# A change to a kernel

A Trainium2 kernel in raw Bass. Each change is traced through the code before it is run; then its result is given, and at the end why.

## The inputs

From the reference program:

~~~python
D_MODEL = 2048
BATCH = 1
SEQ = 256
DEPTH = 1
DEC_BATCH = 8
DEC_SEQ = 4
PAST_LEN = 2048
PAGE_SIZE = 128
RW_HEAD = 64
RW_WIDTH = D_MODEL // 2
RW_HEADS = RW_WIDTH // RW_HEAD
RW_DECAY_RANK = 64
RW_ICLR_RANK = 64
RW_COLS = 3 * RW_WIDTH + RW_DECAY_RANK + RW_ICLR_RANK
RW_SPLITS = (RW_WIDTH, 2 * RW_WIDTH, 3 * RW_WIDTH, 3 * RW_WIDTH + RW_DECAY_RANK)
GN_EPS = 64e-5
ML_HEADS = 4
ML_V_WIDTH = D_MODEL // 2
ML_QK_WIDTH = ML_V_WIDTH // 2
ML_DV = ML_V_WIDTH // ML_HEADS
ML_DQK = ML_QK_WIDTH // ML_HEADS
ML_CHUNK = 64
ML_COLS = 2 * ML_QK_WIDTH + 2 * ML_V_WIDTH + 2 * ML_HEADS
ML_SPLITS = (ML_QK_WIDTH, 2 * ML_QK_WIDTH, 2 * ML_QK_WIDTH + ML_V_WIDTH,
             2 * ML_QK_WIDTH + 2 * ML_V_WIDTH, 2 * ML_QK_WIDTH + 2 * ML_V_WIDTH + ML_HEADS)
POOL_WIDTH = D_MODEL // 2
POOL_WINDOWS = (2, 4, 8, 16)
POOL_GROUPS = len(POOL_WINDOWS)
POOL_GW = POOL_WIDTH // POOL_GROUPS
POOL_BUF = max(POOL_WINDOWS) - 1
N_BRANCH = 3
GATE_COLS = N_BRANCH * D_MODEL
~~~

The reference program's inputs, by name, type and shape:

~~~text
x_prompt: float32 [1, 256, 2048]
x_sample: float32 [8, 4, 2048]
cache_mem_k: float32 [1, 8, 256, 4, 128]
cache_mem_v: float32 [1, 8, 256, 4, 128]
state_rwkv_s: float32 [1, 8, 16, 64, 64]
state_rwkv_shift: float32 [1, 8, 3200]
state_mlstm_c: float32 [1, 8, 4, 128, 256]
state_mlstm_n: float32 [1, 8, 4, 128]
state_mlstm_m: float32 [1, 8, 4]
state_pool: float32 [1, 8, 15, 1024]
mem_prompt: float32 [1, 256, 2048]
g_mix: float32 [1, 2048]
w_in: float32 [1, 2048, 13448]
rw_mu: float32 [1, 3200]
rw_w0: float32 [1, 1024]
rw_w2: float32 [1, 64, 1024]
rw_a0: float32 [1, 1024]
rw_a2: float32 [1, 64, 1024]
rw_k_k: float32 [1, 1024]
rw_k_a: float32 [1, 1024]
rw_r_k: float32 [1, 1024]
rw_gn_w: float32 [1, 1024]
rw_gn_b: float32 [1, 1024]
ml_b_i: float32 [1, 4]
ml_b_f: float32 [1, 4]
ml_gn_w: float32 [1, 1024]
pool_w: float32 [1, 4, 256, 256]
pool_scale: float32 [1, 1024]
w_up_rwkv: float32 [1, 1024, 2048]
w_up_mlstm: float32 [1, 1024, 2048]
w_up_pool: float32 [1, 1024, 2048]
w_out: float32 [1, 2048, 2048]
g_xa: float32 [1, 2048]
g_mem: float32 [1, 2048]
xa_wq: float32 [1, 2048, 512]
xa_wk: float32 [1, 2048, 512]
xa_wv: float32 [1, 2048, 512]
xa_wo: float32 [1, 512, 2048]
g_moe: float32 [1, 2048]
moe_wr1: float32 [1, 2048, 4]
moe_br1: float32 [1, 4]
moe_wr2: float32 [1, 2048, 32]
moe_br2: float32 [1, 32]
moe_wg: float32 [1, 32, 2048, 256]
moe_wu: float32 [1, 32, 2048, 256]
moe_wd: float32 [1, 32, 256, 2048]
g_final: float32 [2048]
~~~

## The kernel

This version passes the check below. Parts that the changes do not touch are left out, as marked.

~~~python
from contextlib import ExitStack
import numpy as np
import concourse.bass as bass
from concourse import mybir
F32 = mybir.dt.float32
F32R = mybir.dt.float32r
ALU = mybir.AluOpType
ACT = mybir.ActivationFunctionType
AX = mybir.AxisListType
P = 128
D = 2048
KD = D // P
NPR = 256
NB, NL = 8, 4
NSM = NB * NL
T = NPR + NSM
HALF = D // 2
KH = HALF // P
RWT = 25
XW = 1 + NPR + NB * (1 + NL)
MLH, DQK, DV = 4, 128, 256
# ... lines 22 to 25 left out
MEM = 256
XH = 4
# ... lines 28 to 34 left out
LEVELS = (1, 2, 4, 8, 16, 32, 64)
BLK = 32
NBLK = P // BLK
NIN = 5
def constants():
# ... lines 40 to 43 left out
    c["lt_le"] = np.concatenate([s < t, s <= t], 1)
    level = {m: (s // (2 * m) == t // (2 * m)) & (s // m < t // m) for m in LEVELS}
    c["ident_c"] = (s % BLK == t[:, :BLK])
    c["level_c"] = np.concatenate([np.tile(level[m][:BLK, :BLK], (NBLK, 1)) for m in LEVELS if m < BLK], 1)
# ... lines 48 to 57 stand in the diff
    c["run_rw"] = np.tile(~(first_ml | (col == P)), (P, 1))
    c["run_ml"] = np.tile(~first_ml, (P, 1))
    c["restart"] = np.tile(np.where(first_ml, -1e30, 0.0), (P, 1))
    c["head_row"] = (s == (np.arange(MLH * P) // P)[None, :])
# ... lines 62 to 64 left out
    at, o = {}, 0
    for n, a in c.items():
        at[n] = (o, o + a.shape[1])
        o += a.shape[1]
    return np.concatenate([a.astype(np.float32) for a in c.values()], 1), at
CONST, CONST_AT = constants()
# ... lines 71 to 77 left out
class Steps:
    def __init__(self, ctx, nc, name, steps):
        self.sem = ctx.enter_context(nc.semaphore(name))
        self.steps = list(steps)
        assert len(set(self.steps)) == len(self.steps)
        self.place = {s: n + 1 for n, s in enumerate(self.steps)}
        self.n = len(self.steps)
        self.next = 0
        self.lap = 0
    def at(self, step, i=0):
        return (i + self.lap) * self.n + self.place[step]
    def done(self, ins, step):
        assert self.steps[self.next % self.n] == step, (step, self.steps[self.next % self.n])
        self.next += 1
        ins.then_inc(self.sem, 1)
    def left_out(self, eng, step, i, count=1):
        assert self.steps[self.next % self.n] == step
        eng.wait_ge(self.sem, self.at(step, i) - 1)
        self.next += count
        eng.sem_inc(self.sem, count)
NPAST = RWT * NB + KH * NB * BUF
def program(nc, A, O):
    with ExitStack() as ctx:
        at = {}
        def sb(name, shape, c=ctx):
            at[name] = -(-nc.sbuf_base // 32) * 32
            return c.enter_context(nc.sbuf_tensor(name, shape, F32))
# ... lines 105 to 108 left out
        def sem(name, c=ctx):
            return c.enter_context(nc.semaphore(name))
        const = sb("const", [P, CONST.shape[1]])
# ... lines 112 to 115 left out
        ps = ctx.enter_context(nc.psum_tensor("ps", [P, 8, 512], F32))
        def K(name, rows=P, a=0, b=None, base=0):
            lo, hi = CONST_AT[name]
            return const[base:base + rows, lo + a:(hi if b is None else lo + b)]
# ... lines 120 to 149 left out
def stage_front(nc, ctx0, A, O, env):
    ring, xn, mrg, ps, const, param, K, par, rwx, o_ml, o_pool, rounded, placed = (
        env[k] for k in "ring xn mrg ps const param K par rwx o_ml o_pool rounded placed".split())
    with ExitStack() as ctx:
        sem = lambda n: ctx.enter_context(nc.semaphore(n))
        H = range(MLH)
# ... lines 156 to 170 left out
        vt = placed("vt", [P, 3, 1024], "front", 4608)
# ... lines 172 to 176 left out
        mean = [placed(f"mean{h}", [P, T], "front", 7680 + T * j) for h, j in enumerate((0, 5, 1, 6))]
# ... lines 178 to 191 left out
        loaded, past, constants_in, small_in, pool_w = (sem(f"f_{n}") for n in "loaded past const small poolw".split())
# ... lines 193 to 195 left out
        squares, rooted, summed, variance, inverse = (sem(f"f_{n}") for n in "squares rooted summed var inverse".split())
# ... lines 197 to 204 left out
        pe_steps, dve_steps, act_steps, pool_steps = ["fg", "gt"] + heads("pool") + turned, [], [], []
# ... lines 206 to 218 left out
        g_ = Steps(ctx, nc, "f_pool", pool_steps + ["pout", "ktm0", "ktm1", "gain", "y0", "o0", "ktm2", "y1", "o1", "ktm3", "y2", "o2", "y3"])
# ... lines 220 to 240 left out
        def _(sp):
# ... lines 242 to 264 left out
            sp.dma_start(const[:, :], A["const"][:, :]).then_inc(constants_in, 16)
# ... lines 266 to 300 left out
        def _(pe):
            mm, ident = nc.tensor.matmul, K("ident")
            def tile(t):
                if t:
                    pe.wait_ge(w_high, t + 1)
                if t >= POOL_TILES:
                    pe.wait_ge(evac, t - 1 if t >= POOL_TILES + 2 else bank(t) + 1)
                o = ps[:, bank(t), 0:T]
                for k in range(KD):
                    if t == 0:
                        pe.wait_ge(*((first_high, k // 4 + 1) if k < 12 else (w_high, 1)))
                        pe.wait_ge(x_high, k + 1)
                        pe.wait_ge(x_rest, k + 1)
                    mm(o, high[:, t % 2, k, :], x_h[:, k, :], start=(k == 0), stop=False)
                    ins = mm(o, high[:, t % 2, k, :], x_l[:, k, :], start=False, stop=False)
                ins.then_inc(high_used, 1)
                pe.wait_ge(w_low, t + 1)
                for k in range(KD):
                    ins = mm(o, w_rest[:, t % SLOTS, k, :], x_h[:, k, :], start=False, stop=(k == KD - 1))
                ins.then_inc(tile_done, 1)
# ... lines 321 to 455 left out
        def _(act):
# ... lines 457 to 497 left out
            for n in range(4):
                act.wait_ge(x_in[n], 16)
                for k in range(4 * n, 4 * n + 4):
                    fn(x_h[:, k, :], x[:, k, :], ACT.Copy, scale=par("g_mix", k)).then_inc(x_high, 1)
# ... lines 502 to 563 left out
        def _(dve):
            ts, tt, stt = nc.vector.tensor_scalar, nc.vector.tensor_tensor, nc.vector.scalar_tensor_tensor
            def rest(t):
                dve.wait_ge(w_high, t + 1)
                tt(w_rest[:, t % SLOTS, :, :], raw[:, t % SLOTS, :, :], high[:, t % 2, :, :], ALU.subtract).then_inc(w_low, 1)
            def evacuate(t):
# ... lines 570 to 572 left out
                scale = DQK ** -0.5 if K0 <= t < V0 else 1.0
                for o, lo, hi, by_seq in outputs(t):
                    n = 8 if t == GIF else P
                    src, by = ps[0:n, bank(t), lo:hi], rstd[0:n, lo:hi]
                    if by_seq:
                        src, by = bl(src), bl(by)
# ... lines 579 to 672 left out
            for k in range(KD):
                dve.wait_ge(x_high, k + 1)
                stt(out=x_l[:, k, :], in0=x[:, k, :], scalar=par("g_mix", k), in1=x_h[:, k, :], op0=ALU.mult,
                    op1=ALU.subtract).then_inc(x_rest, 1)
# ... lines 677 to 724 left out
        def _(pool):
# ... lines 726 to 738 left out
            for h in H:
                src = poolx[:, 2 * h:2 * h + 2, :]
                for i in range(h + 1):
# ... lines 742 to 748 left out
                    src = o
# ... lines 750 to 757 left out
                pool.wait_ge(g_.sem, g_.at(f"mean{h}"))
# ... lines 759 to 800 left out
def stage_rwkv(nc, ctx0, A, O, env):
    ring, xn, mrg, ps, const, param, K, par, rwx, o_ml, o_pool, rounded, placed = (
        env[k] for k in "ring xn mrg ps const param K par rwx o_ml o_pool rounded placed".split())
    with ExitStack() as ctx:
        sem = lambda n: ctx.enter_context(nc.semaphore(n))
        sb = lambda n, s: ctx.enter_context(nc.sbuf_tensor(n, s, F32))
        H = range(2)
        f = sb("f", [P, 11, T])
        r, k, v_, kk, sg, csm, a_, er, ek, ekap, rkk = (f[:, j, :] for j in range(11))
        kr, kb = sb("kr", [P, 2, T]), sb("kb", [P, 2, T])
        dx = sb("dx", [P, XW])
        wa = sb("wa", [P, P])
        tok = sb("tok", [P, 3, 3 * P])
        xm = sb("xm", [P, NIN, 4, BLK])
        bc = sb("bc", [P, 4, BLK])
# ... lines 816 to 828 stand in the diff
        lora, rstd = rwx[:, RWT - 1, 0:T], env["rstd"]
        whole = ring[:, :, :].rearrange("p s n -> p (s n)")
# ... lines 831 to 836 left out
        kkm = scratch[:, 0:1024].rearrange("p (h c x t) -> p h c x t", h=2, c=2, x=2)
        bbm = scratch[:, 1024:2048].rearrange("p (h c x t) -> p h c x t", h=2, c=2, x=2)
# ... lines 839 to 849 left out
        wa_in, st_in, st_out, stp_out = sem("w_wa"), sem("w_stin"), sem("w_stout"), sem("w_stp")
        pe_steps = ["U00", "z", "a", "ss", "H00", "G00", "U01", "H01", "G01", "tr0", "tr1", "tr2"]
# ... lines 852 to 858 stand in the diff
        dve_steps += [f"bk{x}{h}" for x in H for h in H] + ["bc", "x0", "xt", "t0", "sk0", "sk1", "wm0", "w0"]
        dve_steps += ["ub1", "wm1", "w1", "t1", "su0", "st0", "ub2", "l10", "t2", "dx_k", "us_k", "ub3", "kkr", "t3", "su1", "dx_r", "ub4",
                      "us_r", "t4", "ua", "s10", "t5", "u5", "u6", "m10", "l11"]
        dve_steps += ["s0", "s1a", "s1", "ds", "dsp", "ysum", "s11", "d", "m11", "ve", "grec", "y", "bon", "o"]
        v = Steps(ctx, nc, "w_dve", dve_steps)
        act_steps = ["h00", "kksq", "tz", "ta", "root", "h01", "ek", "er", "ekap", "ec", "G00", "G01", "tr0", "tr1", "tr2", "h10"]
# ... lines 865 to 871 stand in the diff
        carrier = sem("w_carrier")
        block = ctx.enter_context(nc.Block())
        N = KH
        def settled(eng):
            eng.sem_inc(carrier, 1)
        def tile(t, i):
            return t[bass.ds(i, 1), :, :].rearrange("o p n -> (o p) n")
        @block.sync
        def _(sp):
            def load_gate(name, i):
                n = ("00", "01", "10", "11").index(name)
                settled(sp)
                src = A["w_g1"][bass.ds(i, 1), n, :, :].rearrange("o p n -> (o p) n")
                sp.dma_start(raw[:, n % 2, :, :].rearrange("p k n -> p (k n)"), src).then_inc(gate_slots[n % 2], 16)
            def load_up(name, i):
                n = ("00", "01", "10", "11").index(name)
                settled(sp)
                src = A["w_u1"][bass.ds(i, 1), n, :, :].rearrange("o p n -> (o p) n")
                sp.dma_start(w_up[:, n % 2, :, :].rearrange("p k n -> p (k n)"), src).then_inc(up_slots[n % 2], 16)
# ... lines 891 to 894 left out
            def load_small(i):
                settled(sp)
                sp.dma_start(wa[:, :], tile(A["w_lora"], i)).then_inc(wa_in, 16)
                sp.dma_start(sts[:, :, :], A["rw_s"][bass.ds(i, 1), :, :, :].rearrange("o p b v -> (o p) b v")).then_inc(st_in, 16)
            def store(i):
                sp.wait_ge(v.sem, v.at("s1", i))
                settled(sp)
                sp.dma_start(tile(O["rw_p"], i), st1[:, :]).then_inc(stp_out, 16)
                sp.wait_ge(v.sem, v.at("dsp", i))
                settled(sp)
                sp.dma_start(O["rw_s"][bass.ds(i, 1), :, :, :].rearrange("o p b v -> (o p) b v"), sts[:, :, :]).then_inc(st_out, 16)
# ... lines 906 to 909 left out
            with sp.Fori(0, N - 1) as i:
# ... lines 911 to 915 left out
                sp.wait_ge(q.sem, q.at("G11", i))
# ... lines 917 to 920 left out
            sp.wait_ge(q.sem, q.at("H11", N - 1))
            sp.dma_start(ring[:, GATE_SLOT[0], :], A["w_gate"][0, :, :]).then_inc(env["merge_slots"][GATE_SLOT[0]], 16)
            store(N - 1)
            sp.wait_ge(q.sem, q.at("G11", N - 1))
# ... lines 925 to 930 left out
        def _(pe):
            mm, ident = nc.tensor.matmul, K("ident")
            pe.sem_inc(q.sem, q.n)
            with pe.Fori(0, N) as i:
                def filler(name, lo, hi):
                    kind, d, b = name[0], int(name[1]), int(name[2])
                    if kind == "U":
                        if lo == 0:
                            pe.wait_ge(up_slots[b], i * 32 + 16 * d + 16)
                            pe.wait_ge(v.sem, v.at(f"m1{b}", i - 1) if d == 0 else v.at(("wm0", "su1")[b], i))
                        for t in range(lo, hi):
                            src = (o_ml, o_pool)[b]
                            ins = mm(ps[:, (1, 7)[b], 0:T], w_up[:, b, t, :], src[:, t, :], start=(t == 0), stop=(t == KH - 1))
                        if hi == KH:
                            q.done(ins, name)
                        return
                    o = ps[:, 6 if name == "G01" else 0, 0:T]
                    if lo == 0:
                        pe.wait_ge(a.sem, a.at("h" + name[1:], i))
                        if name == "G00":
                            pe.wait_ge(xl_in, KD)
                            pe.wait_ge(v.sem, v.at("s11", i - 1))
                        elif name == "G01":
                            pe.wait_ge(a.sem, a.at("ys", i - 1))
                        else:
                            pe.wait_ge(v.sem, v.at({"G10": "s00", "G11": "s10"}[name], i))
                    for t in range(lo, hi):
                        k = t // 2 if t < 2 * KD else t - 2 * KD
                        if t < 2 * KD:
                            ins = mm(o, high[:, k, :], low(k) if t % 2 else x_h[:, k, :], start=(t == 0), stop=False)
                            if t == 2 * KD - 1:
                                q.done(ins, "H" + name[1:])
                            continue
                        if k == 0:
                            pe.wait_ge(v.sem, v.at("l" + name[1:], i))
                        ins = mm(o, w_rest[:, b, k, :], x_h[:, k, :], start=False, stop=(k == KD - 1))
                    if hi == 3 * KD:
                        q.done(ins, name)
                hs = lambda h: slice(64 * h, 64 * h + 64)
# ... lines 970 to 980 left out
                filler("G01", 0, 48)
                pe.wait_ge(v.sem, v.at("kt", i))
                for c in range(3):
                    n = P if c < 2 else NSM
# ... lines 985 to 990 stand in the diff
                    for h in H:
                        b = 3 + 2 * x + h
# ... lines 993 to 1000 left out
                for h in H:
                    if h == 0:
                        pe.wait_ge(a.sem, a.at("tr2", i))
                    else:
# ... lines 1005 to 1021 stand in the diff
                    settled(pe)
                    for j in range(4):
# ... lines 1024 to 1034 left out
                        for j in range(4):
                            ins = mm(ps[block_(n), 3 + j, 0:BLK], uc[block_(j), n, :], zc[block_(j), n, :], start=True, stop=True)
                    q.done(ins, f"t{l}")
# ... lines 1038 to 1044 stand in the diff
                filler("G10", 12, 22)
# ... lines 1046 to 1052 stand in the diff
                back(2)
                pe.wait_ge(g_.sem, g_.at("sx1", i))
                pe.wait_ge(v.sem, v.at("st0", i))
                sample("sz1", lambda h: sxm[:, 1, h, :], lambda h: st_[:, h, :])
# ... lines 1057 to 1060 left out
                pe.wait_ge(a.sem, a.at("sz1", i))
# ... lines 1062 to 1098 left out
                filler("U11", 6, 8)
                vt = lambda c, h, n=P: tok[0:n, c, 64 * h:64 * h + 64]
                pe.wait_ge(v.sem, v.at("su1", i))
                for h in H:
# ... lines 1103 to 1110 stand in the diff
                pe.wait_ge(a.sem, a.at("gs", i))
                pe.wait_ge(v.sem, v.at("u6", i))
                for h in H:
# ... lines 1114 to 1160 stand in the diff
                    mm(o, tok[:, 1, P + 64 * h:P + 64 * h + 64], vt(1, h), start=True, stop=False)
# ... lines 1162 to 1171 stand in the diff
                q.done(mm(ps[:, 3, 0:T], K("heads"), sg, start=True, stop=True), "mean")
                q.done(mm(ps[:, 4, 0:T], K("heads"), rkk, start=True, stop=True), "bonus")
                pe.wait_ge(v.sem, v.at("s1", i))
# ... lines 1175 to 1177 left out
        def _(act):
# ... lines 1179 to 1185 left out
            with act.Fori(0, N) as i:
                def split(name, lo=0, hi=KD):
                    n = order.index(name)
                    if lo == 0:
                        act.wait_ge(gate_slots[n % 2], i * 32 + 16 * (n // 2) + 16)
                        act.wait_ge(q.sem, q.at("H" + order[n - 1], i if n else i - 1))
# ... lines 1192 to 1213 left out
                a.done(fn(ekap, csm, ACT.Exp, scale=-ALPHA), "ekap")
                a.done(fn(ec[:, :], cen[:, :], ACT.Exp, scale=-ALPHA), "ec")
                tanh("00")
                tanh("01")
# ... lines 1218 to 1224 stand in the diff
                    if l > 1:
                        act.wait_ge(q.sem, q.at(f"t{l - 1}", i))
# ... lines 1227 to 1233 stand in the diff
                        split("11", 8, 16)
                act.wait_ge(v.sem, v.at("t4", i))
# ... lines 1236 to 1245 left out
                a.done(fn(z6, ps[64:128, 3, 0:256].rearrange("p (j t) -> p j t", j=4), ACT.Copy), "z6")
                tanh("10")
# ... lines 1248 to 1261 stand in the diff
                act.wait_ge(v.sem, v.at("dsp", i))
                fn(er[:, NPR:T], ps[:, 3, NPR:T], ACT.Copy)
                a.done(fn(sg, ps[:, 6, 0:T], ACT.Copy), "ys")
# ... lines 1265 to 1273 left out
        def _(dve):
# ... lines 1275 to 1287 left out
            tt(dx[:, 0:XW - 1], rwx[:, 24, 0:XW - 1], rwx[:, 24, 1:XW], ALU.subtract).then_inc(dxd, 1)
# ... lines 1289 to 1293 left out
            for n, (out, row) in enumerate(((k, 8), (r, 0))):
                tt(dx[:, 0:XW - 1], rwx[:, row, 0:XW - 1], rwx[:, row, 1:XW], ALU.subtract).then_inc(dxd, 1)
# ... lines 1296 to 1300 left out
            with dve.Fori(0, N) as i:
# ... lines 1302 to 1329 left out
                v.done(nc.vector.tensor_copy(cen[:, :], er[:, 63:NPR:P]), "cen")
# ... lines 1331 to 1343 left out
                def merge(d, b):
# ... lines 1345 to 1348 left out
                    if b == 1:
                        dve.wait_ge(g_.sem, g_.at("m0", i) if d else g_.at("m1", i - 1))
# ... lines 1351 to 1382 left out
                level = lambda l: K("level_c")[:, l * BLK:(l + 1) * BLK].unsqueeze(1).to_broadcast([P, 4, BLK])
                v.done(tt(xm[:, 0, :, :], bc[:, :, :], level(0), ALU.mult), "x0")
                W("x0")
                v.done(nc.vector.transpose(flat(uc), flat(xm[:, 0, :, :])), "xt")
                W("xt")
# ... lines 1388 to 1396 stand in the diff
                        W("w0")
                    v.done(tt(wtmp.rearrange("p (b n) -> p b n", b=NB), ps[0:64, (1, 7)[h], :].rearrange("p (b n) -> p b n", b=NB),
                              K("of_seq", 64).unsqueeze(2).to_broadcast([64, NB, 64]), ALU.mult), f"wm{h}")
# ... lines 1400 to 1407 left out
                def differences(n, off):
                    x = rwx[:, bass.ds(i + off, 1), :].rearrange("p o x -> p (o x)")
                    v.done(tt(dx[:, 0:XW - 1], x[:, 0:XW - 1], x[:, 1:XW], ALU.subtract), f"dx_{n}")
                def mixes(n, out, off):
                    x = rwx[:, bass.ds(i + off, 1), :].rearrange("p o x -> p (o x)")
                    W(f"dx_{n}")
# ... lines 1414 to 1428 stand in the diff
                updated(2)
                differences("k", 9)
                mixes("k", k, 9)
                turned(3)
                W("us_k")
# ... lines 1434 to 1440 stand in the diff
                updated(4)
                W("t4")
# ... lines 1443 to 1449 left out
                WQ("u6")
                v.done(ts(um[0:64, :, 64:128], j4(ps[0:64, 5, 0:256]), -1.0, None, ALU.mult), "u6")
# ... lines 1452 to 1460 stand in the diff
                v.done(tt(sts[:, :, :], sts[:, :, :], ps[:, 5, :].rearrange("p (b n) -> p b n", b=NB), ALU.add), "ds")
                W("ds")
                v.done(tt(sts[:, :, :], sts[:, :, :], seq(er)[:, :, NL - 1:NL].to_broadcast([P, NB, 64]), ALU.mult), "dsp")
                WA("ys")
# ... lines 1465 to 1478 left out
                v.done(stt(out=rwx[:, bass.ds(i, 1), 0:T].rearrange("p o t -> p (o t)"), in0=ekap, scalar=par("gn_b", i),
                           in1=csm, op0=ALU.add, op1=ALU.add), "o")
        @block.gpsimd
        def _(pool):
# ... lines 1483 to 1491 stand in the diff
                nc.gpsimd.tensor_copy(low(k), x_old[:, k, :]).then_inc(xl_in, 1)
            with pool.Fori(0, N) as i:
                level = lambda l, n: K("level_c")[:, l * BLK:(l + n) * BLK].rearrange("p (l t) -> p l t", l=n)
# ... lines 1495 to 1514 stand in the diff
            pool.wait_ge(q.sem, q.at("U11", N - 1))
            for k in range(10, KD):
# ... lines 1517 to 1526 left out
ROWS = (P, P, NSM)
AHEAD_ROWS = 5
def expert_places(env):
# ... lines 1530 to 1532 left out
    return dict(
        halves=[(half["a"], half["b"]), (half["c"], half["d"]), (half["e"], half["f"])],
# ... lines 1535 to 1537 left out
def load_half(sp, A, env, n, j, u, to=None, done=None):
    src = A["w_egu"][bass.ds(j, 1), n, :, :] if n < 4 else A["w_ed"][bass.ds(j, 1), n - 4, :, :]
    src = src.rearrange("o p n -> (o p) n")
    to = env["late"]["halves"][n % 3][u] if to is None else to
    sp.dma_start(to[:, :], src[:, u * SLOT:(u + 1) * SLOT]).then_inc(done or env["expert_slots"][n % 3][u], 16)
def stage_merge(nc, ctx0, A, O, env):
    ring, xn, mrg, ps, const, K, par, rwx, rounded, placed = (
# ... lines 1545 to 1550 left out
    with ExitStack() as ctx:
        sem = lambda n: ctx.enter_context(nc.semaphore(n))
# ... lines 1553 to 1561 left out
        vt = placed("vT", [P, XH, MEM], "work", 8192)
# ... lines 1563 to 1576 left out
        mean, rooted, inverse, mem_n = sem("g_mean"), sem("g_root"), sem("g_inv"), sem("g_memn")
# ... lines 1578 to 1585 left out
        def tile(t, i):
            return t[bass.ds(i, 1), :, :].rearrange("o p n -> (o p) n")
# ... lines 1588 to 1608 left out
        def _(sp):
# ... lines 1610 to 1617 left out
            for u, src in enumerate(units):
# ... lines 1619 to 1622 left out
                sp.dma_start(ring[:, OUT_SLOT[u % 3], :], src).then_inc(oslots[u % 3], 16)
# ... lines 1624 to 1643 left out
        def _(pe):
            mm, ident = nc.tensor.matmul, K("ident")
# ... lines 1646 to 1695 left out
        def _(act):
# ... lines 1697 to 1735 left out
            for j in range(TILES):
                if j + 1 < TILES:
                    split_out(j + 1)
                if j == SUM_AFTER + 1:
                    act.wait_ge(mean, 1)
# ... lines 1741 to 1749 left out
                if KD <= j < KD + XH:
                    for k in range(4 * (j - KD), 4 * (j - KD) + 4):
                        evacuated(act, k)
                        nc.scalar.activation(xq_h[:, k, :], res[:, k, :], ACT.Copy, scale=par("g_xa", k)).then_inc(q_high, 1)
                if j == KD + XH:
                    act.wait_ge(mean, 2)
# ... lines 1756 to 1766 left out
        def _(dve):
            tt, stt = nc.vector.tensor_tensor, nc.vector.scalar_tensor_tensor
            dve.sem_inc(v.sem, v.n)
            def rest_gate(n, i):
                dve.wait_ge(wh, i * 4 + n + 1)
                tt(gate_cols(rest, n), gate_cols(ring, n), wide_h[:, n % 2, :, :], ALU.subtract).then_inc(wl, 1)
            def rest_up(n, i):
                dve.wait_ge(uh, i * 4 + n + 1)
                tt(up_cols(rest, n), up_cols(ring, n), half_h[:, n % 2, :, :], ALU.subtract).then_inc(ul, 1)
            def rest_out(j):
                dve.wait_ge(wh, KD + j + 1)
                tt(out_cols(rest, j), out_cols(ring, j), wide_h[:, j % 2, :, :], ALU.subtract).then_inc(wl, 1)
# ... lines 1779 to 1795 left out
            for k in range(KH):
                dve.wait_ge(rh, k + 1)
                tt(r_l[:, k, :], rwx[:, k, 0:T], r_h[:, k, :], ALU.subtract).then_inc(rl, 1)
            rest_up(0, 0)
            turns(dve, turn)
            for k in range(KD):
                dve.wait_ge(mh, k + 1)
                tt(m_l[:, k, :], mrg[:, k, :], m_h[:, k, :], ALU.subtract).then_inc(ml, 1)
            def variance(n, bank, acc, width):
                dve.wait_ge(norm_sums, n)
                nc.vector.tensor_scalar(acc[:, :], ps[:, bank, 0:width], 1.0 / D, RMS_EPS, ALU.mult, ALU.add).then_inc(mean, 1)
# ... lines 1807 to 1809 left out
            for j in range(TILES):
# ... lines 1811 to 1826 left out
                if KD <= j < KD + XH:
                    for k in range(4 * (j - KD), 4 * (j - KD) + 4):
                        dve.wait_ge(q_high, k + 1)
                        stt(out=xq_l[:, k, :], in0=res[:, k, :], scalar=par("g_xa", k), in1=xq_h[:, k, :], op0=ALU.mult,
                            op1=ALU.subtract).then_inc(q_rest, 1)
# ... lines 1832 to 1834 left out
                if j >= KD + 2 * XH:
# ... lines 1836 to 1842 left out
                    if j >= TILES - 2:
                        n = j - TILES + 2
                        dve.wait_ge(xo_high, n + 1)
                        tt(xo_block(rest, n), xo_block(ring, n), xo_wide(n), ALU.subtract).then_inc(xo_rest, 1)
# ... lines 1847 to 1873 left out
def stage_cross(nc, ctx0, A, O, env):
    ring, res, ps, const, K, rounded, placed = (env[k] for k in "ring xn ps const K rounded placed".split())
# ... lines 1876 to 1879 left out
    with ExitStack() as ctx:
        pr = placed("pr", [P, 3, MEM], "mrg")
        seen, pt = placed("seen", [P, P], "mrg", 768), placed("pt", [P, 2, 2, P], "mrg", 1024)
# ... lines 1883 to 1886 left out
        scale = float(P) ** -0.5
# ... lines 1888 to 1890 left out
        J = range(9)
# ... lines 1892 to 1894 left out
        pe_steps = ["s0", "s1"] + sum([ahead("s", j) + [f"t{j}"] + ([f"o{j - 1}"] if j else []) + (["seen"] if j == 6 else []) for j in J], []) + ["o8"]
# ... lines 1896 to 1941 left out
        def _(pe):
            mm, ident = nc.tensor.matmul, K("ident")
# ... lines 1944 to 1991 left out
                    pe.wait_ge(a.sem, a.at("seen"))
                    q.done(nc.tensor.transpose(ps[:, 4, P:2 * P], seen[:, :], ident), "seen")
# ... lines 1994 to 2021 left out
        def _(act):
# ... lines 2023 to 2029 left out
            def results(j):
                act.wait_ge(q.sem, q.at("seen" if order[j] is None else f"o{j}"))
                src, out = attended(j, ot_h)
# ... lines 2033 to 2075 left out
        def _(dve):
# ... lines 2077 to 2082 left out
            def results(j):
                dve.wait_ge(a.sem, a.at(f"o{j}"))
                src, out = attended(j, ot_l)
# ... lines 2086 to 2108 left out
def stage_moe(nc, ctx0, A, O, env):
    ring, res, ps, const, K, par, placed, rounded = (env[k] for k in "ring xn ps const K par placed rounded".split())
    halves, wr, br, x2t, y, acc, square = (env["late"][k] for k in "halves wr br x2t y acc square".split())
# ... lines 2112 to 2114 left out
    with ExitStack() as ctx:
        sem = lambda n: ctx.enter_context(nc.semaphore(n))
        sb = lambda n, s, t=F32: ctx.enter_context(nc.sbuf_tensor(n, s, t))
# ... lines 2118 to 2149 left out
        pe_steps = ["t", "u0"] + [f"s{k}" for k in range(KH)] + ["u1"] + [f"s{k}" for k in range(KH, KD)]
# ... lines 2151 to 2162 left out
        def _(sp):
# ... lines 2164 to 2196 left out
            for n, done in ((12, 4), (0, 5), (4, 6), (8, 7)):
                sp.wait_ge(f_done, done)
                src = fin[0][:, n:n + 4, :] if n < 12 else fin[1][:, :, :]
# ... lines 2200 to 2202 left out
        def _(pe):
            mm, ident = nc.tensor.matmul, K("ident")
# ... lines 2205 to 2221 left out
            for c in range(C):
                for e in range(c + 1):
                    left = (earlier if e == c else ones)[0:ROWS[e], :]
# ... lines 2225 to 2301 left out
                pe.wait_ge(ar.sem, ar.at("g0"))
# ... lines 2303 to 2306 left out
                pe.wait_ge(ar.sem, ar.at("g1"))
# ... lines 2308 to 2322 left out
                pe.wait_ge(a.sem, a.at("x1", i - 1))
# ... lines 2324 to 2326 left out
                pe.wait_ge(a.sem, a.at("x2", i - 1))
# ... lines 2328 to 2375 left out
            act.wait_ge(vr.sem, vr.at("var"))
# ... lines 2377 to 2653 left out
def kernel(**inputs):
# ... lines 2655 to 2658 left out
    A = {n: nc.dram_tensor(f"in_{n}", a.shape, F32, kind="ExternalInput").ap() for n, a in arrays.items()}
# ... lines 2660 to 2663 left out
~~~

## The check

Each version is built for the chip and then run in the instruction-level simulator with its race detector on. The run must end, and the outputs must be finite and agree with the reference within bounds. A version can fail by a data race, a semaphore race, a deadlock, NaN or inf, wrong values, a read of memory that it has not written, or a refusal by the build. The simulator fills memory that was never written with NaN and refuses most reads of bytes that still belong to an earlier tile. The race detector takes semaphore waits and drains, with what follows from them, as order. Queue order serves between TensorE's matmuls and transposes, except in the row-tile case below; on another engine it does not order a compute instruction's write after an earlier compute instruction's read, whatever the distance. It also counts as data races, when nothing orders them, two engines on one PSUM bank and 32-partition quadrant, reads included; two matmuls from different row tiles of one tiling mode into one bank and quadrant; and two Pool instructions in which different Q7 cores both read or both write the same 16 partitions, the cores being counted from each operand's start partition. A wait on an engine's compute instruction covers its earlier compute instructions. Most reads of SBUF or PSUM bytes last written under another tensor's name are refused, padding included.

## Change 1, to the kernel above

~~~diff
--- before.py
+++ after.py
@@ -48,10 +48,11 @@
     c["heads"] = (s // 64 == t // 64)
     c["ones"] = np.ones((P, P))
     c["ones_dv"] = np.full((P, P), 1.0 / DV)
-    same = (s // NL == t // NL)[:, :NSM] & (s < NSM)
-    c["seq_lt_le"] = np.concatenate([same & (s < t)[:, :NSM], same & (s <= t)[:, :NSM]], 1)
+    ss, ts = s % NSM, t[:, :NSM]
+    same = (ss // NL == ts // NL) & (s < 2 * NSM)
+    c["seq_lt_le"] = np.concatenate([same & (ss < ts), same & (ss <= ts)], 1)
     for m in (1, 2):
-        c[f"seq_level{m}"] = level[m][:, :NSM] & (s < NSM)
+        c[f"seq_level{m}"] = np.tile(level[m][:NSM, :NSM], (P // NSM, 1)) & (s < 2 * NSM)
     c["of_seq"] = ((s % NSM) // NL == np.arange(NB)[None, :])
     col = np.arange(T)
     first_ml = (col == 0) | ((col >= NPR) & ((col - NPR) % NL == 0))
@@ -816,13 +817,15 @@
         tm64 = sb("tm64", [P, 4, 64])
         rhs = sb("rhs", [P, 3, P])
         nsa = sb("nsa", [P, 3, P])
-        sk = sb("sk", [NSM, 2, 2, 2, NSM])
-        su, st_, sz = (sb(n, [NSM, 2, NSM]) for n in ("su", "st_", "sz"))
-        sxm = sb("sxm", [NSM, 2, 2, NSM])
+        sk = sb("sk", [2 * NSM, 2, 2, NSM])
+        upper = slice(NSM, 2 * NSM)
+        su, st_, sz = (sb(n, [2 * NSM, 2, NSM])[upper, :, :] for n in ("su", "st_", "sz"))
+        sxm = sb("sxm", [2 * NSM, 2, 2, NSM])[upper, :, :, :]
+        ident_s = const[upper, CONST_AT["ident"][0] + NSM:CONST_AT["ident"][0] + 2 * NSM]
         sts = sb("sts", [P, NB, 64])
-        vx, nx = sb("vx", [NSM, NB, P]), sb("nx", [NSM, NB, P])
+        vnx = sb("vnx", [2 * NSM, NB, P])
         s0t = sb("s0t", [64, 2, 64])
-        cen, ec, st0, st1 = sb("cen", [P, 2]), sb("ec", [P, 2]), sb("st0", [P, 64]), sb("st1", [P, 64])
+        cen, ec, st0, st1 = sb("cen", [P, 2]), sb("ec", [P, 2]), sb("st0", [P, P]), sb("st1", [P, 64])
         gtmp = sb("gtmp", [P, T])
         half = sb("half", [P, 2 * KH])
         env["sb"]("x_low_end", [P, T], ctx)
@@ -852,7 +855,7 @@
         pe_steps += [f"bk{x}{h}" for x in H for h in H] + ["sk0", "sk1", "w0", "w1"]
         pe_steps += ["z1", "ub1", "t1", "sz0", "H10", "z2", "ub2", "t2", "sz1", "z3", "ub3", "t3", "su1", "U10", "z4", "ub4", "t4", "G10",
                      "z5", "u5", "z6", "u6", "U11"]
-        pe_steps += ["g0", "gs", "sa0", "sas", "y0", "ys", "s0", "g1", "H11", "sa1", "y1", "s1", "ds", "G11", "mean", "bonus", "var"]
+        pe_steps += ["g0", "gs", "sa0", "sas", "y0", "s0", "ys", "g1", "H11", "sa1", "y1", "s1", "ds", "G11", "mean", "bonus", "var"]
         q = Steps(ctx, nc, "w_pe", pe_steps)
         dve_steps = ["dx_v", "us_v", "sg", "a", "cs", "cen", "csc", "csm", "ssm", "l00",
                      "rec", "kk", "kap", "rt", "b", "bt", "l01", "ka", "kp", "kt", "rkk", "s00", "m00", "s01", "m01"]
@@ -865,7 +868,7 @@
         act_steps += ["z1", "z2", "sz1", "z3", "z4", "h11", "td", "z5", "ud", "z6", "G10"]
         act_steps += ["g0", "gs", "sa0", "sas", "g1", "sa1", "ys", "G11", "sq", "groot"]
         a = Steps(ctx, nc, "w_act", act_steps)
-        g_ = Steps(ctx, nc, "w_pool", ["x1", "sx0", "x2", "sx1", "vx", "m0", "nx", "m1"])
+        g_ = Steps(ctx, nc, "w_pool", ["x1", "sx0", "x2", "sx1", "m0", "nx", "m1"])
         for s_ in (q, v, a, g_):
             s_.lap = 1
         dxd, cleared = sem("w_dx"), sem("w_cleared")
@@ -985,6 +988,9 @@
                     if c == 1:
                         pe.wait_ge(v.sem, v.at("m00", i))
                     for j, src in enumerate((v_, kb[:, 0, :], kb[:, 1, :])):
+                        if c == j == 2:
+                            ins = mm(ps[upper, 2, P:2 * P], src[:, NPR:T], ident, start=True, stop=True)
+                            continue
                         ins = nc.tensor.transpose(ps[0:n, (5, 1, 2)[c], j * P:(j + 1) * P], src[:, c * P:c * P + n], ident)
                     q.done(ins, f"tr{c}")
                 for x in H:
@@ -1005,17 +1011,17 @@
                         pe.wait_ge(v.sem, v.at("bk00", i))
                     settled(pe)
                     for x in H:
-                        ins = mm(ps[0:NSM, 2 + h, x * 64:x * 64 + 64], kb[hs(h), x, NPR:T], kr[hs(h), :, NPR:T],
+                        ins = mm(ps[NSM * x:NSM * x + NSM, 2 + h, 0:64], kb[hs(h), x, NPR:T], kr[hs(h), :, NPR:T],
                                  start=True, stop=True)
                     q.done(ins, f"sk{h}")
                 pe.wait_ge(st_in, i * 16 + 16)
-                for h in H:
-                    if h == 1:
-                        pe.wait_ge(v.sem, v.at("m01", i))
-                    settled(pe)
-                    for y in H:
+                pe.wait_ge(v.sem, v.at("m01", i))
+                settled(pe)
+                for y in H:
+                    for h in H:
                         ins = mm(ps[NSM * y:NSM * y + NSM, (1, 7)[h], :], kr[hs(h), y, NPR:T], sts[hs(h), :, :], start=True, stop=True)
-                    q.done(ins, f"w{h}")
+                        if y:
+                            q.done(ins, f"w{h}")
                 def forward(l):
                     pe.wait_ge(g_.sem, g_.at("x1" if l == 1 else "x2", i))
                     pe.wait_ge(v.sem, v.at("sk1" if l == 1 else f"t{l - 1}", i))
@@ -1038,7 +1044,7 @@
                 def sample(step, left, right):
                     settled(pe)
                     for h in H:
-                        ins = mm(ps[0:NSM, 7, h * NSM:(h + 1) * NSM], left(h), right(h), start=True, stop=True)
+                        ins = mm(ps[upper, 7, h * NSM:(h + 1) * NSM], left(h), right(h), start=True, stop=True)
                     q.done(ins, step)
                 filler("G10", 0, 12)
                 forward(1)
@@ -1046,7 +1052,7 @@
                 back(1)
                 pe.wait_ge(v.sem, v.at("wm1", i))
                 pe.wait_ge(g_.sem, g_.at("sx0", i))
-                sample("sz0", lambda h: sxm[:, 0, h, :], lambda h: K("ident", NSM)[:, 0:NSM])
+                sample("sz0", lambda h: sxm[:, 0, h, :], lambda h: ident_s)
                 filler("G10", 22, 32)
                 forward(2)
                 filler("U10", 0, 2)
@@ -1103,8 +1109,8 @@
                     ins = mm(ps[:, 4, 64 * h:64 * h + 64], kkm[:, h, 0, 0, :], vt(0, h), start=True, stop=True)
                 q.done(ins, "g0")
                 for h in H:
-                    o = ps[0:NSM, 4, P + 64 * h:P + 64 * h + 64]
-                    mm(o, sk[:, h, 0, 0, :], vt(2, h, NSM), start=True, stop=False)
+                    o = ps[upper, 4, P + 64 * h:P + 64 * h + 64]
+                    mm(o, sk[0:NSM, h, 0, :], vt(2, h, NSM), start=True, stop=False)
                     ins = mm(o, K("ident", NSM)[:, 0:NSM], s0t[0:NSM, h, :], start=False, stop=True)
                 q.done(ins, "gs")
                 filler("G11", 0, 9)
@@ -1114,47 +1120,43 @@
                     ins = mm(ps[:, 5, 64 * h:64 * h + 64], um[:, 2 * h, :], rhs[:, 0, hs(h)], start=True, stop=True)
                 q.done(ins, "sa0")
                 for h in H:
-                    ins = mm(ps[0:NSM, 5, P + 64 * h:P + 64 * h + 64], su[:, h, :], rhs[0:NSM, 2, hs(h)], start=True, stop=True)
+                    ins = mm(ps[upper, 5, P + 64 * h:P + 64 * h + 64], su[:, h, :], rhs[upper, 2, hs(h)], start=True, stop=True)
                 q.done(ins, "sas")
+                for h in H:
+                    mm(ps[hs(h), 6, 0:P], vt(0, h), kkm[:, h, 0, 1, :], start=True, stop=False)
+                for h in H:
+                    mm(ps[hs(h), 2, 0:64], tok[:, 0, P + 64 * h:P + 64 * h + 64], vt(0, h), start=True, stop=False)
                 pe.wait_ge(a.sem, a.at("sas", i))
                 for h in H:
-                    o = ps[hs(h), 6, 0:P]
-                    mm(o, vt(0, h), kkm[:, h, 0, 1, :], start=True, stop=False)
-                    ins = mm(o, nsa[:, 0, hs(h)], bbm[:, h, 0, 1, :], start=False, stop=True)
+                    ins = mm(ps[hs(h), 6, 0:P], nsa[:, 0, hs(h)], bbm[:, h, 0, 1, :], start=False, stop=False)
                 q.done(ins, "y0")
                 for h in H:
-                    o = ps[hs(h), 6, NPR:T]
-                    mm(o, vt(2, h, NSM), sk[:, h, 0, 1, :], start=True, stop=False)
-                    mm(o, nsa[0:NSM, 2, hs(h)], sk[:, h, 1, 1, :], start=False, stop=True)
+                    ins = mm(ps[hs(h), 2, 0:64], tok[:, 0, 2 * P + 64 * h:2 * P + 64 * h + 64], nsa[:, 0, hs(h)], start=False, stop=True)
+                q.done(ins, "s0")
+                for h in H:
+                    mm(ps[hs(h), 6, NPR:T], tok[0:2 * NSM, 2, hs(h)], sk[:, h, 1, :], start=False, stop=True)
                 for h in H:
                     o = ps[hs(h), 3, NPR:T]
                     ins = mm(o, s0t[NSM:64, h, :], const[NSM:64, CONST_AT["ident"][0] + NSM:CONST_AT["ident"][0] + 64],
                              start=True, stop=True)
                 q.done(ins, "ys")
+                filler("G11", 9, 18)
                 for h in H:
-                    o = ps[hs(h), 2, 0:64]
-                    mm(o, tok[:, 0, P + 64 * h:P + 64 * h + 64], vt(0, h), start=True, stop=False)
-                    ins = mm(o, tok[:, 0, 2 * P + 64 * h:2 * P + 64 * h + 64], nsa[:, 0, hs(h)], start=False, stop=True)
-                q.done(ins, "s0")
-                filler("G11", 9, 18)
+                    mm(ps[:, 4, 64 * h:64 * h + 64], kkm[:, h, 1, 0, :], vt(1, h), start=(h == 0), stop=False)
                 pe.wait_ge(v.sem, v.at("s0", i))
-                for h in H:
-                    o = ps[:, 4 + h, 0:64]
-                    mm(o, kkm[:, h, 1, 0, :], vt(1, h), start=True, stop=False)
-                    ins = mm(o, kr[hs(h), 0, P:NPR], st0[hs(h), :], start=False, stop=True)
-                q.done(ins, "g1")
+                q.done(mm(ps[:, 4, 0:P], kr[:, 0, P:NPR], st0[:, :], start=False, stop=True), "g1")
                 filler("G11", 18, 32)
                 pe.wait_ge(a.sem, a.at("g1", i))
                 for h in H:
                     ins = mm(ps[:, 4, P + 64 * h:P + 64 * h + 64], um[:, 2 * h + 1, :], rhs[:, 1, hs(h)], start=True, stop=True)
                 q.done(ins, "sa1")
+                for h in H:
+                    mm(ps[hs(h), 6, P:NPR], vt(1, h), kkm[:, h, 1, 1, :], start=True, stop=False)
+                mm(ps[:, 6, P:NPR], st0[:, :], kr[:, 1, P:NPR], start=False, stop=False)
                 filler("G11", 32, 36)
                 pe.wait_ge(a.sem, a.at("sa1", i))
                 for h in H:
-                    o = ps[hs(h), 6, P:NPR]
-                    mm(o, vt(1, h), kkm[:, h, 1, 1, :], start=True, stop=False)
-                    mm(o, nsa[:, 1, hs(h)], bbm[:, h, 1, 1, :], start=False, stop=False)
-                    ins = mm(o, st0[hs(h), :], kr[hs(h), 1, P:NPR], start=False, stop=True)
+                    ins = mm(ps[hs(h), 6, P:NPR], nsa[:, 1, hs(h)], bbm[:, h, 1, 1, :], start=False, stop=True)
                 q.done(ins, "y1")
                 for h in H:
                     o = ps[hs(h), 2, 0:64]
@@ -1162,10 +1164,9 @@
                     ins = mm(o, tok[:, 1, 2 * P + 64 * h:2 * P + 64 * h + 64], nsa[:, 1, hs(h)], start=False, stop=True)
                 q.done(ins, "s1")
                 pe.wait_ge(g_.sem, g_.at("nx", i))
+                settled(pe)
                 for h in H:
-                    o = ps[hs(h), 5, :]
-                    mm(o, tok[0:NSM, 2, P + 64 * h:P + 64 * h + 64], vx[:, :, hs(h)], start=True, stop=False)
-                    ins = mm(o, tok[0:NSM, 2, 2 * P + 64 * h:2 * P + 64 * h + 64], nx[:, :, hs(h)], start=False, stop=True)
+                    ins = mm(ps[hs(h), 5, :], tok[0:2 * NSM, 2, P + 64 * h:P + 64 * h + 64], vnx[:, :, hs(h)], start=True, stop=True)
                 q.done(ins, "ds")
                 filler("G11", 36, 48)
                 pe.wait_ge(v.sem, v.at("ysum", i))
@@ -1218,7 +1219,11 @@
                 for c in range(3):
                     n = P if c < 2 else NSM
                     act.wait_ge(q.sem, q.at(f"tr{c}", i))
-                    a.done(fn(tok[0:n, c, :], ps[0:n, (5, 1, 2)[c], 0:3 * P], ACT.Copy), f"tr{c}")
+                    if c < 2:
+                        a.done(fn(tok[:, c, :], ps[:, (5, 1)[c], 0:3 * P], ACT.Copy), f"tr{c}")
+                    else:
+                        fn(tok[0:NSM, 2, 0:P], ps[0:NSM, 2, 0:P], ACT.Copy)
+                        a.done(fn(tok[0:2 * NSM, 2, P:2 * P], ps[0:2 * NSM, 2, P:2 * P], ACT.Copy), "tr2")
                 split("10")
                 for l in range(1, 5):
                     act.wait_ge(q.sem, q.at(f"z{l}", i))
@@ -1227,7 +1232,7 @@
                     a.done(fn(zc, ps[:, 3:7, 0:BLK], ACT.Copy), f"z{l}")
                     if l == 2:
                         act.wait_ge(q.sem, q.at("sz1", i))
-                        a.done(fn(sz[:, :, :], ps[0:NSM, 7, 0:64].rearrange("p (h t) -> p h t", h=2), ACT.Copy), "sz1")
+                        a.done(fn(sz, ps[upper, 7, 0:64].rearrange("p (h t) -> p h t", h=2), ACT.Copy), "sz1")
                     if l == 3:
                         split("11", 0, 8)
                     if l == 4:
@@ -1248,14 +1253,13 @@
                 act.wait_ge(q.sem, q.at("gs", i))
                 a.done(fn(rhs[:, 0, :], ps[:, 4, 0:P], ACT.Copy), "g0")
                 act.wait_ge(q.sem, q.at("gs", i))
-                a.done(fn(rhs[0:NSM, 2, :], ps[0:NSM, 4, P:2 * P], ACT.Copy), "gs")
+                a.done(fn(rhs[upper, 2, :], ps[upper, 4, P:2 * P], ACT.Copy), "gs")
                 act.wait_ge(q.sem, q.at("sas", i))
                 a.done(fn(nsa[:, 0, :], ps[:, 5, 0:P], ACT.Copy, scale=-1.0), "sa0")
                 act.wait_ge(q.sem, q.at("sas", i))
-                a.done(fn(nsa[0:NSM, 2, :], ps[0:NSM, 5, P:2 * P], ACT.Copy, scale=-1.0), "sas")
+                a.done(fn(tok[upper, 2, 0:P], ps[upper, 5, P:2 * P], ACT.Copy, scale=-1.0), "sas")
                 act.wait_ge(q.sem, q.at("g1", i))
-                fn(rhs[:, 1, 0:64], ps[:, 4, 0:64], ACT.Copy)
-                a.done(fn(rhs[:, 1, 64:128], ps[:, 5, 0:64], ACT.Copy), "g1")
+                a.done(fn(rhs[:, 1, :], ps[:, 4, 0:P], ACT.Copy), "g1")
                 act.wait_ge(q.sem, q.at("sa1", i))
                 a.done(fn(nsa[:, 1, :], ps[:, 4, P:2 * P], ACT.Copy, scale=-1.0), "sa1")
                 act.wait_ge(q.sem, q.at("y1", i))
@@ -1388,9 +1392,7 @@
                 v.done(tt(tc, K("ident_c").unsqueeze(1).to_broadcast([P, 4, BLK]), uc, ALU.subtract), "t0")
                 for h in H:
                     WQ(f"sk{h}")
-                    v.done(tt(sk[:, h, :, :, :].rearrange("p x y t -> p x (y t)"),
-                              ps[0:NSM, 2 + h, 0:128].rearrange("p (x n) -> p x n", x=2),
-                              K("seq_lt_le", NSM).unsqueeze(1).to_broadcast([NSM, 2, 64]), ALU.mult), f"sk{h}")
+                    v.done(tt(sk[:, h, :, :].rearrange("p y t -> p (y t)"), ps[0:2 * NSM, 2 + h, 0:64], K("seq_lt_le", 2 * NSM), ALU.mult), f"sk{h}")
                 def decay(h):
                     WQ(f"w{h}")
                     if h:
@@ -1414,15 +1416,15 @@
                     v.done(mix(x, out, par("mu", i + off)), f"us_{n}")
                 j4 = lambda x: x.rearrange("p (j t) -> p j t", j=4)
                 h2 = lambda x: x.rearrange("p (h t) -> p h t", h=2)
-                one2 = K("ident", NSM)[:, 0:NSM].unsqueeze(1).to_broadcast([NSM, 2, NSM])
+                one2 = ident_s.unsqueeze(1).to_broadcast([NSM, 2, NSM])
                 decay(0)
                 turned(1)
                 decay(1)
                 updated(1)
                 dve.wait_ge(g_.sem, g_.at("sx0", i))
-                v.done(tt(su[:, :, :], one2, sxm[:, 0, :, :], ALU.subtract), "su0")
+                v.done(tt(su, one2, sxm[:, 0, :, :], ALU.subtract), "su0")
                 WQ("sz0")
-                v.done(tt(st_[:, :, :], one2, h2(ps[0:NSM, 7, 0:64]), ALU.subtract), "st0")
+                v.done(tt(st_, one2, h2(ps[upper, 7, 0:64]), ALU.subtract), "st0")
                 rest("10", 0, 8)
                 turned(2)
                 rest("10", 8, 16)
@@ -1434,7 +1436,7 @@
                 v.done(ts(kk, k, par("k_k", i + 1), None, ALU.mult), "kkr")
                 updated(3)
                 WQ("su1")
-                v.done(tt(su[:, :, :], su[:, :, :], h2(ps[0:NSM, 7, 0:64]), ALU.subtract), "su1")
+                v.done(tt(su, su, h2(ps[upper, 7, 0:64]), ALU.subtract), "su1")
                 differences("r", 1)
                 turned(4)
                 mixes("r", r, 1)
@@ -1452,9 +1454,14 @@
                 merge(1, 0)
                 rest("11", 8, 16)
                 WQ("s0")
-                v.done(ts(st0[:, :], ps[:, 2, 0:64], er[:, P - 1:P], ec[:, 1:2], ALU.mult, ALU.mult), "s0")
+                halves = [slice(64 * h, 64 * h + 64) for h in H]
+                for o in halves:
+                    ins = ts(st0[o, o], ps[o, 2, 0:64], er[o, P - 1:P], ec[o, 1:2], ALU.mult, ALU.mult)
+                v.done(ins, "s0")
                 WQ("s1")
-                v.done(tt(st1[:, :], ps[:, 2, 0:64], st0[:, :], ALU.add), "s1a")
+                for o in halves:
+                    ins = tt(st1[o, :], ps[o, 2, 0:64], st0[o, o], ALU.add)
+                v.done(ins, "s1a")
                 W("s1a")
                 v.done(ts(st1[:, :], st1[:, :], er[:, NPR - 1:NPR], None, ALU.mult), "s1")
                 WQ("ds")
@@ -1483,9 +1490,10 @@
             tt = nc.gpsimd.tensor_tensor
             pool.sem_inc(g_.sem, g_.n)
             def spread(out, src):
-                return tt(out, src.unsqueeze(1).to_broadcast([NSM, NB, P]),
-                          K("of_seq", NSM).unsqueeze(2).to_broadcast([NSM, NB, P]), ALU.mult)
+                return tt(out, src.unsqueeze(1).to_broadcast([2 * NSM, NB, P]),
+                          K("of_seq", 2 * NSM).unsqueeze(2).to_broadcast([2 * NSM, NB, P]), ALU.mult)
             nc.gpsimd.memset(um, 0.0)
+            nc.gpsimd.memset(st0[:, :], 0.0)
             nc.gpsimd.memset(tm64[:, :, :], 0.0).then_inc(cleared, 1)
             pool.wait_ge(cleared, 1)
             for k in range(1, KD, 2):
@@ -1495,20 +1503,22 @@
                 pool.wait_ge(v.sem, v.at("bc", i))
                 g_.done(tt(xm[:, 1, :, :], bc[:, :, :], level(1, 1).to_broadcast([P, 4, BLK]), ALU.mult), "x1")
                 def sample_level(l):
-                    g_.done(tt(sxm[:, l, :, :], sk[:, :, 1, 0, :],
-                               K(f"seq_level{LEVELS[l]}", NSM).unsqueeze(1).to_broadcast([NSM, 2, NSM]), ALU.mult), f"sx{l}")
+                    g_.done(tt(sxm[:, l, :, :], sk[upper, :, 0, :],
+                               K(f"seq_level{LEVELS[l]}", NSM, base=NSM).unsqueeze(1).to_broadcast([NSM, 2, NSM]), ALU.mult), f"sx{l}")
                 pool.wait_ge(v.sem, v.at("sk1", i))
+                pool.wait_ge(g_.sem, g_.at("x1", i))
                 sample_level(0)
+                pool.wait_ge(g_.sem, g_.at("sx0", i))
                 g_.done(tt(xm[:, 2:NIN, :, :], bc[:, :, :].unsqueeze(1).to_broadcast([P, NIN - 2, 4, BLK]),
                            level(2, NIN - 2).unsqueeze(2).to_broadcast([P, NIN - 2, 4, BLK]), ALU.mult), "x2")
+                pool.wait_ge(g_.sem, g_.at("x2", i))
                 sample_level(1)
-                pool.wait_ge(a.sem, a.at("tr2", i))
-                g_.done(spread(vx[:, :, :], tok[0:NSM, 2, 0:P]), "vx")
+                pool.wait_ge(g_.sem, g_.at("sx1", i))
                 pool.wait_ge(v.sem, v.at("m01", i))
                 m = mrg[:, bass.ds(i * 2, 1), :].rearrange("p o t -> p (o t)")
                 g_.done(tt(m, m, gtmp[:, :], ALU.add), "m0")
                 pool.wait_ge(a.sem, a.at("sas", i))
-                g_.done(spread(nx[:, :, :], nsa[0:NSM, 2, :]), "nx")
+                g_.done(spread(vnx[:, :, :], tok[0:2 * NSM, 2, 0:P]), "nx")
                 pool.wait_ge(v.sem, v.at("m11", i))
                 m = mrg[:, bass.ds(i * 2 + 1, 1), :].rearrange("p o t -> p (o t)")
                 g_.done(tt(m, m, gtmp[:, :], ALU.add), "m1")
~~~

### Trace

1. Hunks in order.
- Constants: `seq_lt_le` and `seq_level` masks repeat for rows 32 to 63.
- Allocations: `sk` is [64,2,2,32] with x in partitions; `su`, `st_`, `sz`, `sxm` are views at partitions 32:64; `ident_s`; `vnx` replaces `vx`/`nx`; `st0` is [128,128].
- Steps: `s0` precedes `ys` on PE; `vx` leaves Pool.
- PE: tr2 by matmul into `ps[upper,2,P:2P]`; `sk` by column tile; `w` loops interchanged; `sample`, `gs`, `sas` at 32:64; y0/s0/ys/g1/y1/ds regrouped (banks 2, 4, 5, 6).
- ACT: tr2 split in two; `sas` written into `tok[upper,2,0:P]`; `g1` one copy.
- DVE: `sk`, `su`, `st_` operands; `st0`/`st1` per half.
- Pool: `spread` over 64 rows, `st0` memset, own-semaphore waits.

2. Masks. `(s < NSM)` joined with a [P,32] array before, so `s` is a [P,1] column and `ss` is too. Row 32+r gets row r's mask; rows 64 and up are zero. `K("seq_lt_le", 2 * NSM)` is [64,64], columns y then t, as in `sk[:, h, :, :]`. Shapes agree.

3. Space: `vnx` saves 1024 floats per partition, `sk` saves 128, `st0` adds 64. It shrinks.

4. tr2. For c = j = 2, lhsT `src[:, NPR:T]` is [128,32] and rhs the identity, giving the 32×128 transpose of `kb[:,1]` at partitions 32:64, columns 128:256. Column tile 32 agrees with the output start. Does `start=True` disturb quadrant 0? The Trainium skill (PSUM) clears only bits, of the quadrants written. ACT copies `ps[0:NSM,2,0:P]`, then `ps[0:2 * NSM, 2, P:2 * P]`, all written. Columns 2P:3P of chunk 2 are no longer read: ds takes `tok[0:2 * NSM, 2, P + 64 * h:...]`. Closed.

5. sk. For h=0, x=0 and 1 go to partitions 0:32 and 32:64 of bank 2 from rows 0:64; h=1 goes to bank 3 from rows 64:128. Each bank sees one row tile here. DVE reads `ps[0:2*NSM, 2+h, 0:64]` after `WQ(f"sk{h}")`.

6. w. Order is (y0,h0), (y0,h1), (y1,h0) → `w0`, (y1,h1) → `w1`: the step order holds. h=0 always writes bank 1 from rows 0:64, h=1 bank 7 from rows 64:128, so no bank has two row tiles. Does the earlier `m01` wait block? In `dve_steps`, `m01` precedes `bc` and `sk0`, and its PE inputs U01 and G01 come before tr0. No cycle.

7. Sample chain. `sxm`, `su`, `st_`, `sz`, `ident_s` all start at 32, outputs at `ps[upper,7,...]`. DVE's `tt(su, one2, sxm[:, 0, :, :])` has both SBUF inputs in quadrant 1, so the VectorE two-quadrant hang does not arise. `ident_s` takes rows and columns 32:64, a true identity. Bank 7 was drained by `wm1`, waited before sz0.

8. Pool cores. With operands starting at 32, sx0 puts core 0 on partitions 32:48, where x1 used core 2. Is each pair ordered? x1 → `wait g_.at("x1")` → sx0 → wait → x2 → wait → sx1 → wait → m0. Every change of start has a wait, on both sides. `seq_level` uses `base=NSM`, so all sx operands share the start. Memsets and `low(k)` copies are earlier than x1 and covered by its wait. Closed.

9. gs and sas. gs contracts `sk[0:NSM, h, 0, :]` (x=0, lt) with v rows 0:32, then the identity with `s0t[0:NSM]`: both row tile 0, bank 4, output 32:64. ACT moves it to `rhs[upper,2]`; sas contracts `su` and `rhs[upper,2]`, both at 32, into bank 5. ACT reads `ps[upper,5,P:2P]` into `tok[upper,2,0:P]` negated. First readers of those bytes are ys, after `a.at("sas")`, and Pool `nx`, after the same wait. Written first, under `tok`. Next lap, ACT's write waits for `sas` of PE, which follows ds, which waited on `nx`: ordered.

10. Bank 6 bits. The `vt(0,h)` matmuls with `start=True` on 0:128 clear the bits of the bank in quadrants 0-1, then 2-3. ys writes 256:288 with `start=False`: does it add stale data? The bits there are clear and nothing in between writes those columns, so it overwrites. It sums `tok[0:64]` (v, negated sa) with `sk[:, h, 1, :]` (both x, le): the two old products. Later `start=True` on 128:256 clears bits only; y0 and ys data stay, and neither gets another addition. Then `st0` over all 128 partitions adds, and `nsa` adds.

11. Are banks 6 and 2 free before the `sas` wait? PE already waited on ACT `gs` and DVE `u6`, covering their earlier reads; ACT's g0 to sas read banks 4 and 5 only. Some DVE code after u6 (merge(1,0)) is left out; U10 and G10 were written to banks 1 and 0. Bank 2's s0 groups start once per 64-partition half; s1 restarts after `v.at("s0")`. Closed.

12. g1. h=0 with `start=True` clears bank 4, h=1 overwrites columns 64:128, and the full matmul with `st0` adds. Off-diagonal blocks of `st0` must be zero: memset once, and DVE writes only `st0[o, o]`. So column 64h+n gets head h alone. ACT's gs read of bank 4 precedes through the `sas` wait. The second y1 product is block diagonal likewise.

13. Ordering of the memset: `cleared` follows it on Pool, Pool waits, then x1 increments; PE waits x1 and DVE waits sx0 before touching `st0`. DVE's next-lap write waits PE `s0`, after last lap's reads. `s1a` reads `st0` after `WQ("s1")`, which PE reaches after `v.at("s0")`; the two writes are covered by the later one's increment. Closed.

14. ds. K=64 at row 0, `vnx[:, :, hs(h)]` is 512 columns, one bank. Rows 0:32 pair kb0 with v, rows 32:64 kb1 with negated sa: the old sum. `of_seq` uses `s % NSM`, valid on all 64 rows. Bank 5 was read by ACT before `sas`; `g1` no longer reads it. Next-lap `nx` waits ACT `sas`, thus PE past ds. Dropping `vx` loses only the tr2 wait, covered by `sas` on in-order ACT.

15. Row-tile order: ys (64 rows at 0) follows 128-row matmuls into bank 6, and no other matmul there has its mode of 64 rows and 64 output partitions, so no second row tile of that mode is there. `s0t[NSM:64]` goes to bank 3. ds stays on row tile 0.

16. Nothing printed fails. The riskiest access is ys with `start=False` at columns 256:288, closed by the `start=True` of `mm(ps[hs(h), 6, 0:P], vt(0, h), ...)`; next is the Pool core shift, closed by the added `g_` waits. Left-out users of `sk` or `vx` are the residual risk. The forecast is a pass.

Verdict before the run: it passes the check (chance of passing: 84 in 100).

### Result

The version passed the check.

## Why change 1 passed

A near version failed with a data race:

~~~text
RaceCondition: Serialization hazard (Pool instruction with Q7 core 2 reading SBUF partitions 32-47 then Pool instruction with Q7 core 0 reading SBUF partitions 32-47): the earlier instruction is Pool instruction #102 and engine Pool is only synchronized with Pool instructions through #101 when the current instruction issues; two Q7 cores both reading, or both writing, the same 16 SBUF partitions at the same time can corrupt data and hang the Pool engine (seen on trn2 hardware). Make the Pool engine wait for the earlier instruction's completion before it issues the current one.
Earlier instruction:
[cut]
~~~

From that version to this one:

~~~diff
--- before.py
+++ after.py
@@ -1129,5 +1129,5 @@
                 pe.wait_ge(a.sem, a.at("sas", i))
                 for h in H:
-                    ins = mm(ps[hs(h), 6, 0:P], nsa[:, 0, hs(h)], bbm[:, h, 0, 1, :], start=False, stop=True)
+                    ins = mm(ps[hs(h), 6, 0:P], nsa[:, 0, hs(h)], bbm[:, h, 0, 1, :], start=False, stop=False)
                 q.done(ins, "y0")
                 for h in H:
@@ -1165,4 +1165,5 @@
                 q.done(ins, "s1")
                 pe.wait_ge(g_.sem, g_.at("nx", i))
+                settled(pe)
                 for h in H:
                     ins = mm(ps[hs(h), 5, :], tok[0:2 * NSM, 2, P + 64 * h:P + 64 * h + 64], vnx[:, :, hs(h)], start=True, stop=True)
@@ -1506,8 +1507,12 @@
                                K(f"seq_level{LEVELS[l]}", NSM, base=NSM).unsqueeze(1).to_broadcast([NSM, 2, NSM]), ALU.mult), f"sx{l}")
                 pool.wait_ge(v.sem, v.at("sk1", i))
+                pool.wait_ge(g_.sem, g_.at("x1", i))
                 sample_level(0)
+                pool.wait_ge(g_.sem, g_.at("sx0", i))
                 g_.done(tt(xm[:, 2:NIN, :, :], bc[:, :, :].unsqueeze(1).to_broadcast([P, NIN - 2, 4, BLK]),
                            level(2, NIN - 2).unsqueeze(2).to_broadcast([P, NIN - 2, 4, BLK]), ALU.mult), "x2")
+                pool.wait_ge(g_.sem, g_.at("x2", i))
                 sample_level(1)
+                pool.wait_ge(g_.sem, g_.at("sx1", i))
                 pool.wait_ge(v.sem, v.at("m01", i))
                 m = mrg[:, bass.ds(i * 2, 1), :].rearrange("p o t -> p (o t)")
~~~

The pass rests most on the Pool waits that the new start partition of its sample operands calls for. `sample_level` now reads `sk[upper, :, 0, :]` and `const` through `K(..., NSM, base=NSM)`, so core 0 serves partitions 32-47. In `x1` and `x2`, which start at partition 0, core 2 serves them. The Trainium skill (GPSIMD) says consecutive Pool instructions are no barrier between the Q7 cores. The message supplies the deciding rule: two cores must not both read, or both write, the same 16 partitions at once.

The near version lacked four waits: on `x1` before `sample_level(0)`, on `sx0` before the `x2` multiply, on `x2` before `sample_level(1)`, and on `sx1` before `m0`. Its message names core 2 reading 32-47, then core 0 reading 32-47. That is an operand starting at 0 followed by one starting at 32. The likely pair is `x1` then `sx0`, the first such pair in the loop; `x2` then `sx1` has the same cores, and the message does not name the pair. `pool.wait_ge(v.sem, v.at("sk1", i))` does not show `x1` complete, while `pool.wait_ge(g_.sem, g_.at("x1", i))` does. The other three changes of start carry the same protection; each of those without its wait is not run. The near diff also adds `settled(pe)` before `ds` and changes a `stop` flag; the message concerns neither.

On a chip. No chip run of this version is shown, and a pass in the simulator leaves that open.

The trace in hindsight. The forecast was right. No step states a falsehood. Step 8 decided it: core 0 against core 2 on 32:48, with a wait at all four changes of start, which is exactly the pair of cores in the near version's message. Step 16 ranked `ys` with `start=False` above this core shift, yet the shift is where the near version broke; the bit argument of step 10 still holds by the code. Steps 1 and 14 leave out the added `settled(pe)` before `ds`, and step 15 does not take up `sas`, which now sits at row 32 in bank 5. The pass settles both for the checker only. Step 11 set aside the left-out body of `merge(1,0)`, and step 16 left-out users of `sk` or `vx`; the pass settles these for the checker too.

To carry over. When a change moves a Pool operand to another start partition, recount which Q7 core serves each 16 partitions in that instruction and in its Pool neighbours. Require a wait that covers the earlier instruction's completion, or an explicit drain, wherever different cores both read, or both write, the same partitions.
